# A change to a kernel

A Trainium2 kernel in raw Bass. Each change is traced through the code before it is run; then its result is given, and at the end why.

## The inputs

From the reference program:

~~~python
D_MODEL = 1024
BATCH = 1
SEQ = 2048
DEPTH = 2
GRID_W = 64
CTX_LEN = 256
D_MIX = D_MODEL
HEAD_DIM = 64
ATT_W = D_MIX // 2
N_HEADS = ATT_W // HEAD_DIM
N_KV_HEADS = 2
GQA_GROUP = N_HEADS // N_KV_HEADS
KV_W = N_KV_HEADS * HEAD_DIM
CONV_W = D_MIX // 4
FOUR_W = D_MIX - ATT_W - CONV_W
FOUR_HEADS = 4
FOUR_HEAD_DIM = FOUR_W // FOUR_HEADS
CONV_K = 31
WINDOW = 128
BLOCK = 128
ROPE_BASE = 10000.0
EPS = 1e-6
NEG_INF = -1e30
SPLITS = (ATT_W, KV_W, KV_W, ATT_W, CONV_W, CONV_W, CONV_W, FOUR_W, FOUR_W)
IN_W = ATT_W + 2 * KV_W + ATT_W + 3 * CONV_W + 2 * FOUR_W
DEPTH_2 = 1
D_INNER = 2 * D_MODEL
CONV_WIDTH = 4
LRU_WIDTH = D_INNER // 4
LRU_HEADS = 8
LRU_HEAD_DIM = LRU_WIDTH // LRU_HEADS
LRU_C = 8.0
HG_WIDTH = D_INNER // 4
HG_HEAD_DIM = 128
HG_HEADS = HG_WIDTH // HG_HEAD_DIM
HG_CHUNK = 64
SSD_WIDTH = D_INNER // 2
SSD_HEAD_DIM = 64
SSD_HEADS = SSD_WIDTH // SSD_HEAD_DIM
SSD_GROUPS = 2
SSD_STATE = 128
SSD_CHUNK = 128
N_IN = sum(SPLIT_SIZES)
def setup_inputs(seed=0):
    out = dict(first_inputs(seed))
    for name, value in second_inputs(seed + 1).items():
        if name != "x":
            out[name + "_2"] = value
    return out
def setup_inputs(seed=0):
    import zlib
    import numpy as np
    out = dict(_drawn_inputs(seed))
    spreads = {}
    factors = {'b_ada': 2.789,
     'norm_g': 8.0,
     'attn_sink': 8.0,
     'conv_b': 8.0,
     'conv_ln_g': 8.0,
     'conv_ln_b': 8.0,
     'b_four': 8.0,
     'ssd_conv_b_2': 2.704,
     'ssd_d_2': 8.0,
     'ssd_norm_w_2': 2.96}
    for name, (base, spread) in spreads.items():
        noise = np.random.default_rng([zlib.crc32(name.encode()), seed]).standard_normal(out[name].shape)
        drawn = base * np.exp(spread * noise) if base else spread * noise
        out[name] = __import__('jax').numpy.asarray(drawn.astype(out[name].dtype))
    for name, factor in factors.items():
        out[name] = (out[name] * factor).astype(out[name].dtype)
    return out
~~~

## The kernel

This version passes the check below. Parts that the changes do not touch are left out, as marked.

~~~python
from contextlib import ExitStack
import numpy as np
import concourse.bass as bass
import concourse.mybir as mybir
F32 = mybir.dt.float32
BF16 = mybir.dt.bfloat16
F32R = mybir.dt.float32r
I32 = mybir.dt.int32
ALU = mybir.AluOpType
ACT = mybir.ActivationFunctionType
AX = mybir.AxisListType
ds = bass.ds
# ... lines 13 to 18 left out
CH = 512
# ... lines 20 to 24 left out
NKV = 2
GQ = NH // NKV
# ... lines 27 to 32 left out
SW = 1024
SH = 16
SG = 2
# ... lines 36 to 38 left out
def wait(eng, sem, value):
    if not (isinstance(value, int) and value <= 0):
        eng.wait_ge(sem, value)
# ... lines 42 to 77 left out
def bcast(ap, n, axis=1):
    a = ap.unsqueeze(axis)
    shape = list(a.shape)
    shape[axis] = n
    return a.broadcast_to(shape)
def modulations(nc, name, sets, inputs):
# ... lines 84 to 89 left out
    with Stage(nc, name) as s:
# ... lines 91 to 98 left out
        turned, eye, done = s.sem("turned"), s.sem("eye"), s.sem("done")
# ... lines 100 to 134 left out
        def _(act):
# ... lines 136 to 140 left out
            for u in range(STEPS):
                if u < NU:
                    act.wait_ge(mm_done, u + 1)
                    wait(act, turned, u - 1)
# ... lines 145 to 151 left out
                if a is not None:
# ... lines 153 to 158 left out
                    nc.scalar.activation(rs[:, a % 2, 0:W], rs[:, a % 2, 0:W], ACT.Exp, scale=-0.5).then_inc(inverted, 1)
        @block.tensor
        def _(pe):
# ... lines 162 to 164 left out
            def turn(u):
# ... lines 166 to 173 left out
                tr.then_inc(turned, 1)
# ... lines 175 to 192 left out
        def _(dve):
# ... lines 194 to 205 left out
            def mods(m):
                cond, w, b, g, mod, gain, ncond = sets[m]
                dve.wait_ge(turned, (m + 1) * NC)
# ... lines 209 to 223 left out
def project(nc, name, h, N, w, runs, source, tables=None, taps4=None, glu=None, taps31=None):
# ... lines 225 to 237 left out
    with Stage(nc, name) as s:
# ... lines 239 to 266 left out
        swapped, turned, led, parted = s.sem("swapped"), s.sem("turned"), s.sem("led"), s.sem("parted")
# ... lines 268 to 271 left out
        def tiles(eng, body, ahead=None, only=None):
# ... lines 273 to 282 left out
            for r, (kind, count, out, scale) in enumerate(runs):
# ... lines 284 to 287 left out
                if only is None or group == only:
                    start = 0
                    if pairs or at == 0:
                        for q in range(min(2, count)):
                            tile(at, q, kind, q, out, n0 + q, scale, last=final and count == q + 1)
                        start = 1
                    end = pairs - (1 if final and count % 2 == 0 else 0)
                    if end > start:
                        with eng.Fori(start, end, 1) as i:
                            for q in range(2):
                                tile(i + at, q, kind, i * 2 + q, out, i * 2 + (n0 + q), scale)
                    if end < pairs and pairs > 1:
                        for q in range(2):
                            n = (pairs - 1) * 2 + q
                            tile(at + pairs - 1, q, kind, n, out, n0 + n, scale, last=q == 1)
                    if count % 2 and (at or count > 1):
                        tile(at + pairs, 0, kind, count - 1, out, n0 + count - 1, scale, last=True)
# ... lines 305 to 307 left out
        def _(sp):
# ... lines 309 to 320 left out
            def load(kind, it, q, n, out, nth, scale):
# ... lines 322 to 333 left out
        def _(pe):
# ... lines 335 to 349 left out
            def products(kind, it, q, n, out, nth, scale):
# ... lines 351 to 364 left out
        def _(act):
            def lead(it, q):
                if soon and isinstance(it, int) and (it, q) == (1, 0):
                    heads()
                act.wait_ge(w_in[q], it * 16 + 16)
                wait(act, mm_done, it * 2 + (q - 1))
                nc.scalar.activation(wp[:, q, 0], wt[:, q], ACT.Copy).then_inc(led, 1)
            def heads():
                for c in range(NCH):
                    for k in range(KT):
                        act.wait_ge(scaled, c * KT + k + 1)
                        nc.scalar.activation(h[:, 0, k, c * W:(c + 1) * W], xs[c % 2][:, k], ACT.Identity, bias=shift[:, k:k + 1]).then_inc(headed, 1)
            def empty(kind, it, q, n, out, nth, scale):
                t = it * 2 + q
                if isinstance(t, int) and t == 0 and not soon:
                    heads()
# ... lines 381 to 388 left out
                if kind == "decay":
# ... lines 390 to 392 left out
                    nc.scalar.activation(ob[:, q], ps[:, q, :N], ACT.Sigmoid, scale=-1.0)
                    e1 = ub[:, q, 0:N]
                    nc.scalar.activation(e1, ps[:, q, :N], ACT.Abs).then_inc(absd, 1)
                    for n, (fn, scale, bias) in enumerate(((ACT.Exp, -1.0, 0.0), (ACT.Ln, 1.0, 1.0))):
                        act.wait_ge(absd, nth * 3 + (n + 1))
                        nc.scalar.activation(e1, e1, fn, scale=scale, bias=bias).then_inc(absd, 1)
# ... lines 399 to 406 left out
                elif kind in ("conv", "conv_silu"):
                    nc.scalar.activation(ub[:, q, TAPS - 1:], ps[:, q, :N], ACT.Copy).then_inc(emptied, 1)
# ... lines 409 to 412 left out
                else:
                    if not (isinstance(it, int) and it <= kept):
                        act.wait_ge(stored[q], it * 16 - kept * 16)
                    nc.scalar.activation(ob[:, q], ps[:, q, :N], kind, scale=scale).then_inc(emptied, 1)
# ... lines 417 to 421 left out
        def _(dve):
# ... lines 423 to 441 left out
            def conv4(kind, it, q, n, out, nth, scale):
# ... lines 443 to 452 left out
            def decay(kind, it, q, n, out, nth, scale):
# ... lines 454 to 470 left out
            def multiply(kind, it, q, n, out, nth, scale):
# ... lines 472 to 485 left out
            def turn(kind, it, q, n, out, nth, scale):
# ... lines 487 to 489 left out
                for c in range(NCH):
                    cc = slice(c * W, (c + 1) * W)
                    m = nth * NCH + c
                    wait(dve, turned, m * 3 - 3)
                    nc.vector.stream_shuffle(rot[:, c % 2], ps[:, q, cc], swap).then_inc(swapped, 1)
                    stt(ob[:, q, cc], ps[:, q, cc], scale, cs[:, 0, cc], ALU.mult, ALU.mult).then_inc(turned, 1)
                    dve.wait_ge(swapped, m + 1)
                    stt(rot[:, c % 2], rot[:, c % 2], scale, cs[:, 1, cc], ALU.mult, ALU.mult).then_inc(turned, 1)
                    dve.wait_ge(turned, m * 3 + 2)
                    nc.vector.tensor_tensor(ob[:, q, cc], ob[:, q, cc], rot[:, c % 2], ALU.add).then_inc(turned, 1)
                dve.wait_ge(turned, nth * 3 * NCH + 3 * NCH)
# ... lines 501 to 505 left out
        def _(pool):
# ... lines 507 to 509 left out
            def store(kind, it, q, n, out, nth, scale):
# ... lines 511 to 530 left out
def context_keys(nc, name, N, source, wk_d, wv_d, k_out, v_out):
    x_d, row_d, gain, shift = source
    NT, KH = N // P, KT // 2
    with Stage(nc, name) as s:
# ... lines 535 to 564 left out
        def _(act):
            for i in range(2):
                act.wait_ge(w_in[i], 16)
                nc.scalar.activation(wp[:, i, 0], wt[:, i], ACT.Copy).then_inc(led, 1)
# ... lines 569 to 571 left out
            for i in range(2):
                act.wait_ge(mm_done, i + 1)
                nc.scalar.activation(ob[:, i], ps[:, i, 0:N], ACT.Copy).then_inc(emptied, 1)
# ... lines 575 to 601 left out
def attention(nc, name, N, q_d, kc_d, vc_d, sink_d, gate_d, out_d, k_d=None, v_d=None, mask_d=None):
# ... lines 603 to 617 left out
    with Stage(nc, name) as s:
# ... lines 619 to 629 left out
        psS, psT, psO = s.ps("S", [P, 2, 2 * CH]), s.ps("T", [P, 2, CH]), s.ps("O", [P, 2, CH])
# ... lines 631 to 635 left out
        turned, led, freed, summed, gated, signed = (
            s.sem(x) for x in ("turned", "led", "freed", "summed", "gated", "signed"))
# ... lines 638 to 686 left out
        def _(pool):
# ... lines 688 to 703 left out
            def widen(b):
                pool.wait_ge(inverted, b + 1)
                pool.wait_ge(qparted, 2 * min(b + 2, NB))
                wait(pool, turned, (b - 2) * TU + SPREAD + 1)
                pool.tensor_copy(wide[:, b % 2], bcast(rden[:, b % 2], HD, 2)).then_inc(widened, 1)
# ... lines 709 to 723 left out
        def _(pe):
# ... lines 725 to 740 left out
            def turn(b, u):
# ... lines 742 to 747 left out
                tr.then_inc(turned, 1)
# ... lines 749 to 759 left out
            def spread(b):
# ... lines 761 to 765 left out
                tr.then_inc(turned, 1)
# ... lines 767 to 779 left out
        def _(act):
            def key_heads(p):
                c0, c1 = cuts[p]
                act.wait_ge(k_in[p], 32)
                nc.scalar.activation(kA[:, :, c0:c1], kf[:, :, c0:c1], ACT.Copy).then_inc(kled, 1)
            def query_heads(b, half):
# ... lines 786 to 788 left out
                nc.scalar.activation(qs[:, b % 2, part], qf[:, b % 2, part], ACT.Copy).then_inc(qled, 1)
            def exps(b, hh):
                n = b * NH + hh
                act.wait_ge(maxed, n + 1)
                if hh == 0:
                    wait(act, turned, (b - 2) * TU + place(U - 1) + 1)
                nc.scalar.activation(prob[:, b % 2, hh], psS[:, n % 2, S0:S0 + NK], ACT.Exp, bias=nm[:, b % 2, hh:hh + 1], scale=-1.0,
# ... lines 796 to 799 left out
            def heads(b, u):
                n, m = b * TU + place(u), b * U + u
                act.wait_ge(turned, n + 1)
                wait(act, summed, m - 3)
                nc.scalar.activation(pT[:, m % 4, 0], psT[:, n % 2], ACT.Copy).then_inc(led, 1)
            def value_heads(g):
                act.wait_ge(v_in, 32 if win else 16)
                nc.scalar.activation(vs[:, :, 0, 2 * g * HD:(2 * g + 1) * HD], vf[:, :, g * HD:(g + 1) * HD], ACT.Copy).then_inc(vled, 1)
# ... lines 808 to 821 left out
            for t in range(STEPS):
                b, u = divmod(t, SL)
                if u < U and b < NB:
                    heads(b, u)
# ... lines 826 to 834 left out
        def _(dve):
# ... lines 836 to 840 left out
            def maxima(b, hh):
# ... lines 842 to 848 left out
                nc.vector.tensor_tensor_reduce(out=S, in0=S, in1=m, scale=1.0, scalar=nsink[:, 1, hh:hh + 1],
# ... lines 850 to 866 left out
            def scale_gate(b):
                n = b * TU + SPREAD
                dve.wait_ge(turned, n + 1)
# ... lines 870 to 913 left out
def fourier(nc, name, N, u_d, tab_d, headtab_d, wf_d, bf_d, gate_d, out_d):
# ... lines 915 to 926 left out
    with Stage(nc, name) as s:
# ... lines 928 to 946 left out
        NORM = 1.0 / np.sqrt(N * FH)
# ... lines 948 to 969 left out
        def _(dve):
# ... lines 971 to 978 left out
            add, sub, mul = ALU.add, ALU.subtract, ALU.mult
# ... lines 980 to 982 left out
            else:
# ... lines 984 to 1000 left out
                stt(gr[:, 2], t8[:, 2], r, d(0), mul, add)
                stt(gr[:, 6], t8[:, 2], -r, d(0), mul, add)
                stt(gi[:, 2], t8[:, 3], -r, d(2), mul, sub)
                stt(gi[:, 6], t8[:, 3], -r, d(2), mul, add).then_inc(bins, 1)
# ... lines 1005 to 1008 left out
                for pair in ((1, 3), (5, 7)):
                    for m in (1, 2, 3):
                        for k in pair:
                            co, si = float(np.cos(np.pi * m * k / 8)), float(np.sin(np.pi * m * k / 8))
                            step(stt(gr[:, k], pq[:, m - 1], co, t8[:, 8] if m == 1 else gr[:, k], mul, add))
                            s4 = int(round(np.sin(np.pi * k / 2)))
                            if m == 1:
                                step(stt(gi[:, k], pq[:, m + 2], -si, t8[:, 12], mul, sub if s4 > 0 else add))
                            else:
                                step(stt(gi[:, k], pq[:, m + 2], -si, gi[:, k], mul, add))
# ... lines 1019 to 1030 left out
            for c in range(NCH):
                for m in range(2):
# ... lines 1033 to 1036 left out
                    stt(ob[:, c % 2, m, :W], psW[:, k % 4, :W], bf[:, m:m + 1], gate[:, m, c * W:(c + 1) * W], add, mul).then_inc(gated, 1)
        @block.scalar
        def _(act):
            act.wait_ge(wdone, 1)
            for cs in range(2):
                for ct in range(2):
                    last = nc.scalar.activation(wcs[:, cs, ct], psW[:, 2 * cs + ct, 0:C2], ACT.Copy,
                                                scale=float(NORM if cs == 0 else -NORM))
# ... lines 1045 to 1087 left out
def tokens_conformer(nc, name, h, N, w, NW, outs, y, lg_d, lb_d, gate_d, out_d):
# ... lines 1089 to 1092 left out
    with Stage(nc, name) as s:
# ... lines 1094 to 1171 left out
        def _(act):
# ... lines 1173 to 1186 left out
            for k in range(KT):
                act.wait_ge(w_in[k % NWB], 16 * (k // NWB + 1))
                nc.scalar.activation(wp[:, 0, k], wt[:, k % NWB], ACT.Copy).then_inc(led, 1)
# ... lines 1190 to 1193 left out
            for t in range(max(NT, 3 * NCH + 2)):
                if t < NT:
# ... lines 1196 to 1198 left out
                    nc.scalar.activation(ob[:, t % 4], ps[:, t % 4, :NW], ACT.Copy).then_inc(emptied, 1)
# ... lines 1200 to 1234 left out
def project_out(nc, name, N, y_d, w_d, gate, x_d, KY, out_d, row_d=None, middle=None, base=None, last_gain=None, y_gain=None, later=None):
# ... lines 1236 to 1248 left out
    with Stage(nc, name) as s:
# ... lines 1250 to 1323 left out
        def _(act):
            def weights(u):
# ... lines 1326 to 1328 left out
                nc.scalar.activation(wp[:, u % NW, 0], wt[:, u % 2], ACT.Copy).then_inc(led, 1)
            def piece(c, p):
# ... lines 1331 to 1333 left out
                if y_gain is None:
                    nc.scalar.activation(y[:, c % 2, 0, p * KP:(p + 1) * KP], yr[:, m % 2], ACT.Copy).then_inc(yled, 1)
                    return
                for i in range(KP):
                    k = p * KP + i
                    ins = nc.scalar.activation(y[:, c % 2, 0, k], yr[:, m % 2, i], ACT.Copy, scale=y_gain[:, k:k + 1])
                ins.then_inc(yled, 1)
            def root(c):
# ... lines 1342 to 1347 left out
                nc.scalar.activation(rs[:], rs[:], ACT.Exp, scale=-0.5).then_inc(rooted if middle or last_gain else finished, 1)
            def root_again(c):
# ... lines 1350 to 1352 left out
                nc.scalar.activation(tm[:], tm[:], ACT.Exp, scale=-0.5).then_inc(rooted, 1)
# ... lines 1354 to 1472 left out
        def _(dve):
# ... lines 1474 to 1528 left out
            def modulation(j):
                dve.wait_ge(mw_in[j % NMW], 16 * (j // NMW + 1))
                dve.wait_ge(silued, m_n)
                for n in range(m_n):
                    wait(dve, dotted, j * m_n + n)
                    out = mw[:, j % NMW] if products is None else products[:]
                    nc.vector.tensor_tensor_reduce(out=out, in0=mw[:, j % NMW], in1=mc[:, n], scale=1.0, scalar=0.0,
# ... lines 1536 to 1573 left out
def tokens_lru(nc, name, h, N, w, NW, out, x_d, wa_d, ba_d, wx_d, bx_d, lam_d, gate_d, out_d):
# ... lines 1575 to 1578 left out
    with Stage(nc, name) as s:
        wt, wp = s.sb("w", [P, 2, NW]), s.sb("wp", [P, 2, KT, NW], F32R)
        ob = s.sb("ob", [P, 2, NW])
        A, R, I, T = (s.sb(n, [P, 2, HN]) for n in ("A", "R", "I", "T"))
# ... lines 1583 to 1646 left out
        def _(act):
            def empty(t):
# ... lines 1649 to 1651 left out
                nc.scalar.activation(ob[:, t % 2], ps[:, t % 4, :NW], ACT.Copy).then_inc(emptied, 1)
            def head(k):
                act.wait_ge(w_in[k % 2], 16 * (k // 2 + 1))
                nc.scalar.activation(wp[:, 0, k], wt[:, k % 2], ACT.Copy).then_inc(led, 1)
# ... lines 1656 to 1658 left out
            nc.scalar.activation(z[:, 0], z[:, 1], ACT.Exp, scale=-1.0).then_inc(small, 1)
# ... lines 1660 to 1662 left out
            for u in range(U):
# ... lines 1664 to 1671 left out
                nc.scalar.activation(T[:, q], R[:, q], ACT.Tanh, scale=dec[:, 1, k:k + 1])
                nc.scalar.activation(R[:, q], R[:, q], ACT.Exp, scale=dec[:, 0, k:k + 1]).then_inc(expd, 1)
# ... lines 1674 to 1744 left out
def mixers(nc, name, q_d, k_d, cum_d, kc_d, v_d, hgate_d, mask_d, hout_d,
           x_d, z_d, dt_d, bias_d, alog_d, skip_d, tri_d, neg_d, sel_d, rows_d, sout_d):
    N, H = SEQ, HGH
    C = N // P
# ... lines 1749 to 1752 left out
    SHG = SH // SG
    HP = SW // SH
# ... lines 1755 to 1757 left out
    with Stage(nc, name) as s:
        hq, hk = (s.sb(n, [P, 3, H, P]) for n in ("q", "k"))
        both = s.sb("cum", [P, 3 * 2 * H * P + P])
        hkc, hc = (both[:, 0:3 * 2 * H * P].rearrange("p (d w h t) -> p d w h t", d=3, w=2, h=H)[:, :, w] for w in range(2))
        X, S = s.sb("X", [P, 2, NX, H, P]), s.sb("S", [P, 2, H, P])
# ... lines 1763 to 1767 left out
        E, L = s.sb("E", [P, 4, GT, P]), s.sb("L", [P, 2, SHG, P])
        CB, Btok = s.sb("CB", [P, 2, P]), s.sb("Btok", [P, 2, P])
        xdt, xw = s.sb("xdt", [P, 2, SHG, HP]), s.sb("xw", [P, 2, SHG, HP])
        t1, xD, o = s.sb("t1", [P, GT, P]), s.sb("xD", [P, 2, GT, P]), s.sb("o", [P, 4, GT, P])
        sq, rs, state = s.sb("sq", [P, 2, GT, P]), s.sb("rs", [P, P]), s.sb("state", [P, SG, SHG, HP])
# ... lines 1773 to 1775 left out
        dt, dA, ctok, wdt, dec, tmp = (s.sb(n, [P, C, SH]) for n in ("dt", "dA", "ctok", "wdt", "dec", "tmp"))
# ... lines 1777 to 1781 left out
        psB, psX, psM, psY = (s.ps(n, [P, CH]) for n in ("psB", "psX", "psM", "psY"))
        const_in, dt_in, sel_in, mask_in, set_up, eye = (s.sem(n) for n in ("const_in", "dt_in", "sel_in", "mask_in", "set_up", "eye"))
        rounded, filled = s.sem("rounded"), s.sem("filled")
        turned_dt, small, dts, cums, rowsT, row_hi, row_nc, row_lo, row_set = (
            s.sem(n) for n in ("turned_dt", "small", "dts", "cums", "rowsT", "row_hi", "row_nc", "row_lo", "row_set"))
# ... lines 1787 to 1792 left out
        crossed, turned, spread, expd, moved, widened, xtimed, weighted, etimed = (
            s.sem(n) for n in ("crossed", "turned", "spread", "expd", "moved", "widened", "xtimed", "weighted", "etimed"))
        intered, scaled, skipped, yed, joined, mixed, gated, squared, summed, logged, rooted, normed = (
            s.sem(n) for n in ("intered", "scaled", "skipped", "yed", "joined", "mixed", "gated", "squared", "summed", "logged", "rooted", "normed"))
        updated, decayed, stated = (s.sem(n) for n in ("updated", "decayed", "stated"))
# ... lines 1798 to 1820 left out
        def _(sp):
# ... lines 1822 to 1833 left out
            def uload(u):
                c, g, r = u // 2, u % 2, u % 4
                wait(sp, gated, u - 3)
                wait(sp, updated, u - 3)
# ... lines 1838 to 1853 left out
            def eload(u):
# ... lines 1855 to 1857 left out
                for w in range(2):
                    src = rows_d[2, g * SHG:(g + 1) * SHG, at(c)].rearrange("(a w) t -> w a t", w=2)[w]
                    sp.dma_start(E[w * HP:(w + 1) * HP, r], src.unsqueeze(0).broadcast_to([HP, GT, P])).then_inc(e_in[r], 16)
# ... lines 1861 to 1892 left out
        def _(pool):
# ... lines 1894 to 1916 left out
            def widen(u, j):
                pool.wait_ge(moved, u + 1)
                pool.wait_ge(expd, 2 * u + j + 1)
                part = L[:, u % 2, 4 * j:4 * j + 4]
                tt(part, part, bcast(CB[:, u % 2], 4), ALU.mult).then_inc(widened, 1)
            def gate(u):
                pool.wait_ge(mixed, u + 1)
                tt(o[:, u % 4], o[:, u % 4], zb[:, u % 4], ALU.mult).then_inc(gated, 1)
            def store(u):
                c, g = u // 2, u % 2
                pool.wait_ge(normed, u + 1)
                pool.dma_start(sout_d[g * GT:(g + 1) * GT, :, at(c)].rearrange("a p t -> p a t"), o[:, u % 4]).then_inc(s_out[u % 4], 16)
            def hstore(c):
                pool.wait_ge(hscaled, c + 1)
                pool.dma_start(hout_d[:, :, at(c)].rearrange("h p t -> p h t"), ho[:, c % 2]).then_inc(h_out[c % 2], 16)
            for n in range(NM):
                product(0, n)
            for T in range(TICKS + 1):
                u, lv = unit(T), levels(T)
                back = unit(T - 1)
                ahead = lambda i: product(lv[i][0] + 1, lv[i][1]) if lv[i] and lv[i][0] + 1 < C else None
                if unit(T - 3) is not None:
                    store(unit(T - 3))
                if late(T - 1) is not None:
                    hstore(late(T - 1))
                ahead(0)
                if u is not None:
                    widen(u, 0)
                ahead(1)
                if back is not None:
                    gate(back)
                if u is not None:
                    widen(u, 1)
                ahead(2)
                ahead(3)
            for r in range(4):
                pool.wait_ge(s_out[r], 16 * (U // 4))
            for r in range(2):
                pool.wait_ge(h_out[r], 16 * (C // 2))
        @block.scalar
        def _(act):
            def hexps(c, n):
                q, d = c % 2, c % 3
                if n < LEVELS:
                    act.wait_ge(differed, c * LEVELS + n + 1)
                    x = X[:, q, n].rearrange("p h t -> p (h t)").rearrange("p (g b m) -> p g b m", b=2, m=P >> (n + 1))
                    k, w = (x[:, :, b, 0] if n == LEVELS - 1 else x[:, :, b] for b in range(2))
                    nc.scalar.activation(k, k, ACT.Exp, scale=-1.0)
                    nc.scalar.activation(w, w, ACT.Exp).then_inc(hexpd, 1)
                    return
                act.wait_ge(h_in[d], 64 * (c // 3 + 1))
                wait(act, houted, c - 1)
                nc.scalar.activation(X[:, q, LEVELS], hc[:, d], ACT.Exp).then_inc(hexpd, 1)
                for h in range(H):
                    ins = nc.scalar.activation(X[:, q, LEVELS + 1, h], hkc[:, d, h], ACT.Exp, scale=-1.0, bias=hc[:, d, h, P - 1:P])
                ins.then_inc(hexpd, 1)
                wait(act, hstated, c - 1)
                nc.scalar.activation(last[:, q], hc[:, d, :, P - 1], ACT.Exp).then_inc(hexpd, 1)
            def keys(c):
                act.wait_ge(kturned, c + 1)
                wait(act, hupdated, c)
                nc.scalar.copy(ktok[:], psK[:]).then_inc(kmoved, 1)
            def hsquare(c):
                act.wait_ge(hgated, c + 1)
                wait(act, hsummed, c)
                nc.scalar.activation(hsq[:].rearrange("p h t -> p (h t)"), psO[:], ACT.Square).then_inc(hsquared, 1)
            def hroot(c):
                act.wait_ge(hsummed, c + 1)
                wait(act, hscaled, c)
                nc.scalar.activation(hrs[:], psM[:, 3 * P:4 * P], ACT.Ln, bias=eps[:, 0:1]).then_inc(hlogged, 1)
                act.wait_ge(hlogged, c + 1)
                nc.scalar.activation(hrs[:], hrs[:], ACT.Exp, scale=-0.5).then_inc(hrooted, 1)
            def spreads(u):
                act.wait_ge(e_in[u % 4], 32 * (u // 4 + 1))
                nc.scalar.activation(E[:, u % 4], E[:, u % 4], ACT.Exp, scale=-1.0).then_inc(etimed, 1)
            def exps(u, j):
                act.wait_ge(spread, 2 * u + j + 1)
                wait(act, yed, u - 1)
                nc.scalar.activation(L[:, u % 2, 4 * j:4 * j + 4].rearrange("p h t -> p (h t)"), psB[:], ACT.Exp).then_inc(expd, 1)
            def moves(u):
                act.wait_ge(turned, u + 1)
                wait(act, widened, 2 * (u - 1))
# ... lines 1999 to 2004 stand in the diff
                wait(act, joined, u - 1)
                for a in range(GT):
                    ins = nc.scalar.activation(xD[:, u % 2, a], xs[:, u % 4, a], ACT.Copy, scale=skip[:, g * GT + a:g * GT + a + 1])
                ins.then_inc(skipped, 1)
            def square(u):
                act.wait_ge(gated, u + 1)
                wait(act, summed, u - 1)
                nc.scalar.activation(sq[:, u % 2], o[:, u % 4], ACT.Square).then_inc(squared, 1)
            def root(u):
                act.wait_ge(summed, u + 1)
                wait(act, normed, u)
                nc.scalar.activation(rs[:], psM[:, 2 * P:3 * P], ACT.Ln, bias=eps[:, 0:1]).then_inc(logged, 1)
                act.wait_ge(logged, u + 1)
                nc.scalar.activation(rs[:], rs[:], ACT.Exp, scale=-0.5).then_inc(rooted, 1)
            def row_heads(r):
                cc = slice(r * CH, (r + 1) * CH)
                act.wait_ge(rowsT, r + 1)
                act.wait_ge(filled, 3)
                nc.scalar.activation(A[0:SH, cc], (psY, psB)[r % 2][0:SH], ACT.Copy, scale=-1.0).then_inc(row_hi, 1)
            def row_rests(r):
                cc = slice(r * CH, (r + 1) * CH)
                act.wait_ge(row_lo, r + 1)
                nc.scalar.activation(A[32:32 + SH, cc], lrow[:, r % 2], ACT.Copy).then_inc(row_set, 1)
            nc.scalar.preload_act_table_set("natural_log_exp_and_others")
            for n in range(3):
                hexps(0, n)
            act.wait_ge(const_in, 80)
            nc.scalar.activation(alog[:], alog[:], ACT.Exp).then_inc(small, 1)
            act.wait_ge(dts, 1)
            nc.scalar.activation(tmp[:], dt[:], ACT.Abs).then_inc(small, 1)
            act.wait_ge(small, 2)
            nc.scalar.activation(tmp[:], tmp[:], ACT.Exp, scale=-1.0).then_inc(small, 1)
            act.wait_ge(small, 3)
            nc.scalar.activation(tmp[:], tmp[:], ACT.Ln, bias=1.0).then_inc(small, 1)
            for n in range(3, LEVELS + 1):
                hexps(0, n)
            act.wait_ge(sel_in, 32)
            for b in range(2):
                nc.scalar.activation(Bm[:, b].rearrange("r q t -> r (q t)"), L[0:ROWS].rearrange("p a h t -> p (a h t)"), ACT.Copy).then_inc(filled, 1)
            nc.scalar.activation(A[:].rearrange("r (b t) -> r b t", b=4), bcast(xdt[0:ROWS, 0].rearrange("p h e -> p (h e)"), 4), ACT.Copy).then_inc(filled, 1)
            act.wait_ge(eye, 2)
            nc.scalar.activation(identR[:], ident[:], ACT.Copy)
            nc.scalar.activation(negR[:], neg[:], ACT.Copy).then_inc(rounded, 1)
            act.wait_ge(set_up, 6)
            act.wait_ge(filled, 3)
            for T in range(TICKS + 1):
                u, lv = unit(T), levels(T)
                back = unit(T - 1)
                ahead = lambda i: hexps(lv[i][0] + 1, lv[i][1]) if lv[i] and lv[i][0] + 1 < C else None
                if T == 0:
                    act.wait_ge(dts, 5)
                    nc.scalar.activation(wdt[:], wdt[:], ACT.Exp).then_inc(small, 1)
                    nc.scalar.activation(dec[:].rearrange("p c h -> p (c h)"), psM[:, 0:C * SH], ACT.Exp).then_inc(small, 1)
                    row_heads(0)
                    row_heads(1)
                if T == 1:
                    row_heads(2)
                    row_heads(3)
                if u is not None:
                    spreads(u)
# ... lines 2065 to 2070 stand in the diff
                    exps(u, 1)
                ahead(1)
                if T < 2:
                    row_rests(2 * T + 1)
                if tail(T) is not None:
                    hsquare(tail(T))
                if T % 2 == 1 and T < 2 * C:
                    keys(T // 2)
                if u is not None:
                    skips(u)
                if back is not None:
                    square(back)
                ahead(2)
                if unit(T - 2) is not None:
                    root(unit(T - 2))
                if late(T) is not None:
                    hroot(late(T))
                ahead(3)
        @block.vector
        def _(dve):
            ts, tt, stt = nc.vector.tensor_scalar, nc.vector.tensor_tensor, nc.vector.scalar_tensor_tensor
            mul, add, sub = ALU.mult, ALU.add, ALU.subtract
            def difference(c, n):
                if n >= LEVELS:
                    return
                q, d = c % 2, c % 3
                if n == 0:
                    dve.wait_ge(h_in[d], 64 * (c // 3 + 1))
                    wait(dve, houted, c - 1)
                m, size = P >> (n + 1), H * P
                terms = both[:, d * 2 * size:d * 2 * size + 2 * (size + m)].rearrange("p (b s) -> p b s", b=2)[:, :, 0:size]
                terms = terms.rearrange("p b (g r) -> p b g r", r=2 * m)[:, :, :, 0:m].rearrange("p b g m -> p g b m")
                edge = both[:, (d * 2 + 1) * size:(d * 2 + 2) * size].rearrange("p (g r) -> p g r", r=2 * m)[:, :, m - 1:m]
                x = X[:, q, n].rearrange("p h t -> p (h t)").rearrange("p (g b m) -> p g b m", b=2, m=m)
                tt(x, terms, edge.unsqueeze(3).broadcast_to([P, size // (2 * m), 2, m]), sub).then_inc(differed, 1)
            def pick(c, n):
                dve.wait_ge(levelled, c * NM + n + 1)
                wait(dve, houted, c - 1)
                wait(dve, picked, c * NM + n)
                if n < LEVELS:
                    chosen = queries(bcast(mask[:, n], H), n)
                    nc.vector.copy_predicated(queries(S[:, c % 2], n), chosen, scores(n)).then_inc(picked, 1)
                    return
                nc.vector.copy_predicated(S[:, c % 2], bcast(mask[:, n], H), psL[:, n % 2].rearrange("p (h t) -> p h t", h=H)).then_inc(picked, 1)
            def hgates(c):
                dve.wait_ge(houted, c + 1)
                dve.wait_ge(hg_in[c % 2], 16 * (c // 2 + 1))
                wait(dve, h_out[c % 2], 16 * (c // 2))
                tt(ho[:, c % 2], psO[:].rearrange("p (h t) -> p h t", h=H), hgate[:, c % 2], mul).then_inc(hgated, 1)
            def hupdate(c):
                dve.wait_ge(hupdated, c + 1)
                dve.wait_ge(hexpd, (c + 1) * NE)
                wait(dve, hstated, c)
                for h in range(H):
                    ins = stt(hstate[:, c % 2, h], hstate[:, 1 - c % 2, h], last[:, c % 2, h:h + 1], psK[:, h * P:(h + 1) * P], mul, add)
                ins.then_inc(hstated, 1)
            def hscale(c):
                dve.wait_ge(hrooted, c + 1)
                tt(ho[:, c % 2], ho[:, c % 2], bcast(hrs[:], H), mul).then_inc(hscaled, 1)
            def heads(t, u):
                return t[:, u // 2, u % 2 * SHG:(u % 2 + 1) * SHG]
            def xtimes(u):
                dve.wait_ge(turned, u + 1)
# ... lines 2134 to 2141 stand in the diff
                wait(dve, s_out[u % 4], 16 * (u // 4))
                y = o[:, u % 4]
                tt(y, psY[:].rearrange("p (a t) -> p a t", a=GT), xD[:, u % 2], add).then_inc(joined, 1)
                dve.wait_ge(joined, u + 1)
                tt(y, y, t1[:], add).then_inc(mixed, 1)
            def scale(u):
                dve.wait_ge(intered, u + 1)
                dve.wait_ge(etimed, u + 1)
                wait(dve, mixed, u)
                tt(t1[:], psY[:].rearrange("p (a t) -> p a t", a=GT), E[:, u % 4], mul).then_inc(scaled, 1)
            def norm(u):
                dve.wait_ge(rooted, u + 1)
                tt(o[:, u % 4], o[:, u % 4], bcast(rs[:], GT), mul).then_inc(normed, 1)
            def advance(u):
                g = u % 2
                dve.wait_ge(intered, u + 1)
                wait(dve, stated, u - 1)
                tt(state[:, g], state[:, g], bcast(heads(dec, u), HP, 2), mul).then_inc(decayed, 1)
                dve.wait_ge(decayed, u + 1)
                dve.wait_ge(updated, u + 1)
                tt(state[:, g], state[:, g], psX[:].rearrange("p (h e) -> p h e", h=SHG), add).then_inc(stated, 1)
            def row_full(r):
                dve.wait_ge(row_hi, r + 1)
                if r >= 2:
                    dve.wait_ge(row_set, r - 1)
                    dve.wait_ge(row_out[r - 2], 48)
                cc = slice(r * CH, (r + 1) * CH)
                ts(nrow[:, r % 2], (psY, psB)[r % 2][0:SH], -1.0, None, mul).then_inc(row_nc, 1)
                dve.wait_ge(row_nc, r + 1)
                tt(lrow[:, r % 2], nrow[:, r % 2], A[0:SH, cc].bitcast(F32), sub).then_inc(row_lo, 1)
            nc.vector.memset(S[:], 0.0).then_inc(set_up, 1)
            nc.vector.memset(hstate[:], 0.0).then_inc(set_up, 1)
            nc.vector.memset(state[:], 0.0).then_inc(set_up, 1)
            nc.vector.memset(ones[:], 1.0).then_inc(set_up, 1)
            nc.vector.memset(mean[:], 1.0 / (GT * P)).then_inc(set_up, 1)
            nc.vector.memset(eps[:], EPS).then_inc(set_up, 1)
            for n in range(3):
                difference(0, n)
            dve.wait_ge(const_in, 80)
            dve.wait_ge(turned_dt, 1)
            tt(dt[:], psX[:, 0:C * SH].rearrange("p (c h) -> p c h", h=SH), bcast(bias[:], C), add).then_inc(dts, 1)
            for n in range(3, LEVELS):
                difference(0, n)
            dve.wait_ge(dts, 1)
            dve.wait_ge(small, 4)
            stt(dt[:], dt[:], 0.0, tmp[:], ALU.max, add).then_inc(dts, 1)
            dve.wait_ge(dts, 2)
            stt(dA[:], dt[:], -1.0, bcast(alog[:], C), mul, mul).then_inc(dts, 1)
            dve.wait_ge(set_up, 6)
            dve.wait_ge(mask_in, 16)
            dve.wait_ge(cums, 1)
            nc.vector.tensor_copy(ctok[:].rearrange("p c h -> p (c h)"), psX[:, C * SH:2 * C * SH]).then_inc(dts, 1)
            dve.wait_ge(dts, 4)
            tt(wdt[:].rearrange("p c h -> p (c h)"), psM[:, 0:C * SH], ctok[:].rearrange("p c h -> p (c h)"), sub).then_inc(dts, 1)
            for T in range(TICKS + 1):
                u, lv = unit(T), levels(T)
                back = unit(T - 1)
                def hg(i):
                    if lv[i]:
                        c, n = lv[i]
                        pick(c, n)
                        if c + 1 < C:
                            difference(c + 1, n)
                hg(0)
                if T < 2:
                    row_full(2 * T)
                if T == 0:
                    dve.wait_ge(small, 5)
                    tt(wdt[:], wdt[:], dt[:], mul).then_inc(dts, 1)
                    dve.wait_ge(dts, 6)
                    dve.wait_ge(small, 6)
                if tail(T) is not None:
                    hgates(tail(T))
                    hupdate(tail(T))
                if u is not None:
                    xtimes(u)
                hg(1)
                if T < 2:
                    row_full(2 * T + 1)
                if back is not None:
                    join(back)
                hg(2)
                if u is not None:
                    scale(u)
                    advance(u)
                hg(3)
                if unit(T - 2) is not None:
                    norm(unit(T - 2))
                if late(T) is not None:
                    hscale(late(T))
        @block.tensor
        def _(pe):
            mm = nc.tensor.matmul
            def level(c, n):
                q, d = c % 2, c % 3
                if n < LEVELS:
                    pe.wait_ge(hmult, c * NM + n + 1)
                else:
                    pe.wait_ge(h_in[d], 64 * (c // 3 + 1))
                wait(pe, picked, c * NM + n - 1)
                for h in range(H):
                    if n < LEVELS:
                        ins = mm(scores(n)[:, h], X[:, q, n, h], queries(X[:, q, n], n)[:, h], start=True, stop=True)
                    else:
                        ins = mm(psL[:, n % 2, h * P:(h + 1) * P], hk[:, d, h], hq[:, d, h], start=True, stop=True)
                ins.then_inc(levelled, 1)
            def keys(c):
                pe.wait_ge(hexpd, c * NE + LEVELS + 2)
                wait(pe, hstated, c)
                for h in range(H):
                    ins = nc.tensor.transpose(psK[:, h * P:(h + 1) * P], X[:, c % 2, LEVELS + 1, h], ident[:])
                ins.then_inc(kturned, 1)
            def output(c):
                q = c % 2
                pe.wait_ge(picked, (c + 1) * NM)
                pe.wait_ge(hmult, (c + 1) * NM)
                pe.wait_ge(v_in[q], 16 * (c // 2 + 1))
                wait(pe, hstated, c)
                wait(pe, hsquared, c)
                for h in range(H):
                    out = psO[:, h * P:(h + 1) * P]
                    mm(out, v[:, q, h * P:(h + 1) * P], S[:, q, h], start=True, stop=False)
                    ins = mm(out, hstate[:, 1 - q, h], X[:, q, LEVELS, h], start=False, stop=True)
                ins.then_inc(houted, 1)
                pe.wait_ge(kmoved, c + 1)
                for h in range(H):
                    ins = mm(psK[:, h * P:(h + 1) * P], ktok[:, h * P:(h + 1) * P], v[:, q, h * P:(h + 1) * P], start=True, stop=True)
                ins.then_inc(hupdated, 1)
            def turn(u):
                r = u % 4
                pe.wait_ge(u_in[r], 64 * (u // 4 + 1))
                wait(pe, moved, u)
                if u >= 3:
                    pe.wait_ge(logged, u - 2)
                if late(u + LAG - 1) is not None:
                    pe.wait_ge(hlogged, late(u + LAG - 1) + 1)
                mm(psM[:, 0:P], Bt[:, r], Ct[:, r], start=True, stop=True)
                nc.tensor.transpose(psM[:, P:2 * P], Bt[:, r], ident[:])
                wait(pe, stated, u)
                for a in range(GT):
                    ins = nc.tensor.transpose(psX[:, a * P:(a + 1) * P], xs[:, r, a], ident[:])
                ins.then_inc(turned, 1)
            def exponents(u, j):
                c, g = u // 2, u % 2
                pe.wait_ge(b_in[c % 2], 16 * (c // 2 + 1))
                wait(pe, expd, 2 * u + j)
                mm(psB[:], A[:, at(c)], Bm[:, c % 2, 2 * g + j], start=True, stop=False)
                mm(psB[:], identR[:], bcast(negR[:], 4), start=False, stop=True).then_inc(spread, 1)
            def inside(u):
                pe.wait_ge(widened, 2 * u + 2)
                pe.wait_ge(xtimed, u + 1)
                pe.wait_ge(scaled, u + 1)
                for h in range(SHG):
                    rows = slice(h % 2 * HP, h % 2 * HP + HP)
                    ins = mm(psY[rows, h // 2 * P:(h // 2 + 1) * P], xdt[:, u % 2, h], L[:, u % 2, h], start=True, stop=True)
                ins.then_inc(yed, 1)
            def between(u):
                wait(pe, joined, u)
                wait(pe, stated, u - 1)
                for a in range(GT):
# ... lines 2302 to 2307 stand in the diff
            def total(u):
                pe.wait_ge(squared, u + 1)
                for a in range(GT):
                    ins = mm(psM[:, 2 * P:3 * P], mean[:], sq[:, u % 2, a], start=(a == 0), stop=(a == GT - 1))
                ins.then_inc(summed, 1)
            def htotal(c):
                pe.wait_ge(hsquared, c + 1)
                for h in range(H):
                    ins = mm(psM[:, 3 * P:4 * P], mean[:], hsq[:, h], start=(h == 0), stop=(h == H - 1))
                ins.then_inc(hsummed, 1)
            def rows(r):
                if r >= 2:
                    pe.wait_ge(row_nc, r - 1)
                for i in range(4):
                    ins = nc.tensor.transpose((psY, psB)[r % 2][0:SH, i * P:(i + 1) * P], ctok[:, 4 * r + i], ident[:])
                ins.then_inc(rowsT, 1)
            pe.wait_ge(eye, 2)
            pe.wait_ge(dt_in, 16)
            for c in range(C):
                ins = nc.tensor.transpose(psX[:, c * SH:(c + 1) * SH], dtT[:, c * P:(c + 1) * P], ident[0:SH, 0:SH])
            ins.then_inc(turned_dt, 1)
            pe.wait_ge(set_up, 6)
            pe.wait_ge(const_in, 80)
            pe.wait_ge(dts, 3)
            mm(psX[:, C * SH:2 * C * SH], tri[:], dA[:].rearrange("p c h -> p (c h)"), start=True, stop=True)
            mm(psM[:, 0:C * SH], ones[:], dA[:].rearrange("p c h -> p (c h)"), start=True, stop=True).then_inc(cums, 1)
            for T in range(TICKS + 1):
                u, lv = unit(T), levels(T)
                back = unit(T - 1)
                if lv[0]:
                    level(*lv[0])
                if T < 2:
                    if T == 0:
                        pe.wait_ge(dts, 4)
                    rows(2 * T)
                    rows(2 * T + 1)
                if T == 1:
                    pe.wait_ge(small, 6)
                    pe.wait_ge(rounded, 1)
                if tail(T) is not None:
                    output(tail(T))
                if u is not None:
                    if u == 0:
                        pe.wait_ge(row_nc, 4)
                        pe.wait_ge(row_set, 4)
                    turn(u)
                    exponents(u, 0)
                if lv[1]:
                    level(*lv[1])
                if T % 2 == 1 and T < 2 * C:
                    keys(T // 2)
                if back is not None:
                    inside(back)
                if lv[2]:
                    level(*lv[2])
                if u is not None:
                    exponents(u, 1)
                if u is not None:
                    pe.wait_ge(moved, u + 1)
                if unit(T - 2) is not None:
                    wait(pe, logged, unit(T - 2))
                if T >= 3:
                    wait(pe, hlogged, min(T // 2 - 1, C))
                if late(T) is not None:
                    htotal(late(T))
                if unit(T - 2) is not None:
                    total(unit(T - 2))
                if u is not None:
                    between(u)
                    update(u)
                if lv[3]:
                    level(*lv[3])
def load_constants(nc, loads, one, zeros):
    with Stage(nc, "init") as s:
        z = s.sb("z", [P, P])
        loaded, zeroed, padded = s.sem("loaded"), s.sem("zeroed"), s.sem("padded")
        block = s.block()
        @block.vector
        def _(dve):
            nc.vector.memset(one, 1.0)
# ... lines 2388 to 2397 left out
def program(nc, t, out):
# ... lines 2399 to 2401 left out
    with ExitStack() as keep:
# ... lines 2403 to 2418 left out
        for l in range(DEPTH):
# ... lines 2420 to 2422 left out
            for part in ("c", ""):
# ... lines 2424 to 2430 left out
                with ExitStack() as mixer:
                    cy = mixer.enter_context(nc.sbuf_tensor(f"cy{n}", [P, 2, N], F32))
                    with nc.sbuf_tensor(f"h{n}", [P, 2, KT, N], F32R) as h:
                        q, u = dram(f"q{n}", [4, P, N]), dram(f"u{n}", [N // P, P, 2 * P])
                        gates, y = dram(f"gates{n}", [8, P, N]), dram(f"y{n}", [8, P, N])
                        turn = ACT.Copy if part else "rope"
# ... lines 2437 to 2450 left out
                fourier(nc, f"four{n}", N, u, t[f"fourier{N}"], t["heads"], t["w_four"][l], t["b_four"][l], gates[6:8], y[6:8])
# ... lines 2452 to 2464 left out
        with nc.sbuf_tensor("h_2", [P, 2, KT, SEQ], F32R) as h:
            project(nc, "in_2", h, SEQ, t["w_in_2"], [("conv", 4, ax, 1.0), ("conv_silu", 12, xbc, 1.0), ("decay", 4, (hk, hcum, hkc), 1.0),
                                                      (ACT.Silu, 20, gates, 1.0), (ACT.Copy, 1, dt, 1.0)],
# ... lines 2468 to 2484 left out
    before, after = np.where(r >= q, 0.0, -NEG), np.where(r <= q, 0.0, -NEG)
# ... lines 2486 to 2532 left out
def head_order():
    heads = [g * GQ + j for j in range(GQ) for g in range(NKV)]
    return np.concatenate([np.arange(h * HD, (h + 1) * HD) for h in heads])
def layout(a):
# ... lines 2537 to 2543 left out
    t = {
# ... lines 2545 to 2556 left out
        "rope": rope_tables(), "window": window_masks(), "heads": head_table(),
# ... lines 2558 to 2588 left out
~~~

## The check

Each version is built for the chip and then run in the instruction-level simulator with its race detector on. The run must end, and the outputs must be finite and agree with the reference within bounds. A version can fail by a data race, a semaphore race, a deadlock, NaN or inf, wrong values, a read of memory that it has not written, or a refusal by the build. The simulator fills memory that was never written with NaN and refuses most reads of bytes that still belong to an earlier tile.

## Change 1, to the kernel above

~~~diff
--- before.py
+++ after.py
@@ -1999,6 +1999,15 @@
                 nc.scalar.copy(CB[:, u % 2], psM[:, 0:P])
                 wait(act, updated, u - 1)
                 nc.scalar.copy(Btok[:, u % 2], psM[:, P:2 * P]).then_inc(moved, 1)
+            def weigh(u):
+                c, g = u // 2, u % 2
+                act.wait_ge(turned, u + 1)
+                act.wait_ge(dts, 6)
+                wait(act, updated, u - 1)
+                for h in range(SHG):
+                    n = g * SHG + h
+                    ins = nc.scalar.activation(xw[:, u % 2, h], psX[:, h * HP:(h + 1) * HP], ACT.Copy, scale=wdt[:, c, n:n + 1])
+                ins.then_inc(weighted, 1)
             def skips(u):
                 g = u % 2
                 act.wait_ge(u_in[u % 4], 64 * (u // 4 + 1))
@@ -2065,6 +2074,8 @@
                     exps(u, 0)
                     moves(u)
                 ahead(0)
+                if u is not None:
+                    weigh(u)
                 if T < 2:
                     row_rests(2 * T)
                 if u is not None:
@@ -2134,8 +2145,6 @@
                 x = psX[:].rearrange("p (h e) -> p h e", h=SHG)
                 wait(dve, yed, u - 1)
                 tt(xdt[:, u % 2], x, bcast(heads(dt, u), HP, 2), mul).then_inc(xtimed, 1)
-                wait(dve, updated, u - 1)
-                tt(xw[:, u % 2], x, bcast(heads(wdt, u), HP, 2), mul).then_inc(weighted, 1)
             def join(u):
                 dve.wait_ge(yed, u + 1)
                 dve.wait_ge(skipped, u + 1)
@@ -2302,6 +2311,7 @@
                     ins = mm(psY[:, a * P:(a + 1) * P], state[:, u % 2, 2 * a:2 * a + 2].rearrange("p h e -> p (h e)"), Ct[:, u % 4], start=True, stop=True)
                 ins.then_inc(intered, 1)
             def update(u):
+                pe.wait_ge(xtimed, u + 1)
                 pe.wait_ge(weighted, u + 1)
                 pe.wait_ge(moved, u + 1)
                 mm(psX[:], Btok[:, u % 2], xw[:, u % 2].rearrange("p h e -> p (h e)"), start=True, stop=True).then_inc(updated, 1)
~~~

### Trace

1. The diff, hunk by hunk.
   - Hunk 1 adds ACT `weigh(u)`. It waits `turned`, `dts` 6 and `updated`, reads `psX` and `wdt`, writes `xw[:, u % 2]` in eight pieces, and increments `weighted`.
   - Hunk 2 calls `weigh(u)` on ACT after `ahead(0)` and before `row_rests` and `exps(u, 1)`.
   - Hunk 3 drops from DVE `xtimes(u)` the wait on `updated` and the `xw` product with its `weighted` increment.
   - Hunk 4 adds `pe.wait_ge(xtimed, u + 1)` in `update(u)`, which rewrites `psX`.

2. Shapes and operands. SH = 16 and SG = 2, so SHG = 8; HP = SW // SH = 64. For h = 0 the piece is `psX[:, 0:64]`, for h = 7 it is `psX[:, 448:512]`; together they cover all 512 columns of the bank. `heads(wdt, u)` was chunk `u // 2`, heads `u % 2 * 8` onward. The new index gives u = 0: c 0, n 0..7; u = 17: c 8, n 8..15; u = 31: c 15, n 8..15. These are the same numbers. The scale is a [P, 1] fp32 SBUF operand, and ScalarE may read PSUM and write SBUF. Copy with a per-partition scale computes the former product. Values and legality close.

3. Is `wdt` final when ACT reads it? ACT writes the exponential at T = 0 with `small` 5. DVE waits for 5, runs `tt(wdt[:], wdt[:], dt[:], mul).then_inc(dts, 1)`, and that is the sixth `dts` increment (bias add, softplus, dA, ctok, difference, product). All six come from DVE. `act.wait_ge(dts, 6)` closes the read. No later printed line rewrites `wdt`.

4. Is `xw` reused too early? The slot `u % 2` was last read by `update(u - 2)`, whose completion brings `updated` to u - 1. `wait(act, updated, u - 1)` is skipped for u = 0 and 1, is 1 for u = 2, and 30 for u = 31. This closes. The eight activations write disjoint columns. The increment rides on the last, and the ScalarE queue is strict FIFO, so `weighted` u + 1 covers all eight. Only ACT now increments `weighted`, so no second source can meet the PE wait.

5. Removed DVE wait on `updated`: it protected `xw`, which DVE no longer writes. `xdt` keeps `wait(dve, yed, u - 1)`, and `inside(u - 2)` brings `yed` to u - 1. Closed.

6. Write after read on `psX`. `update(u)` overwrites the bank after both `xtimed` u + 1 and `weighted` u + 1, so both readers have finished. Next `turn(u + 1)` waits `stated` u + 1, reached after `advance(u)` reads the update. ACT's reads of unit u ended before `update(u)` on the same in-order PE stream. At u = 0, 1, 2 and 31 the chain is the same. PE against each reader is closed.

7. Cycle? The definition of `unit` is left out, but `turn(0)` waits `row_set` 4, so on the passing order unit 0 starts only after the ticks that issue `row_rests(3)`. In a middle tick, u = 10, ACT does `exps(10, 0)`, `moves(10)`, `ahead(0)`, `weigh(10)`. The last waits `turned` 11, which `moves(10)` has already needed, and `updated` 9, likewise needed there. `dts` 6 needs DVE's T = 0 work, which needs `small` 5, issued by ACT at T = 0. So `weigh` brings no wait that can hang. PE in `update(10)` waits `xtimed` 11; DVE needs `turned` 11 and `yed` 9 for that, both from earlier PE instructions. No cycle arises.

8. Reader against reader on `psX`. DVE runs
   `dve.wait_ge(turned, u + 1)` ... `tt(xdt[:, u % 2], x, ...)`, with `x = psX[:]`.
   ACT runs
   `act.wait_ge(turned, u + 1)` ... `nc.scalar.activation(xw[:, u % 2, h], psX[:, h * HP:(h + 1) * HP], ...)`.
   Does anything order the two? DVE's other wait is `yed` u - 1, a PE increment. ACT's others are `dts` 6, constant after T = 0, and `updated` u - 1. ACT never waits `xtimed`, and DVE never waits `weighted`. Before `weigh(u)`, ACT performs `moves(u)` (`turned`, `widened`) and hexps in `ahead(0)`, which may wait `differed` for a later chunk; DVE issues that `difference(c + 1, n)` in `hg(0)`, before `xtimes(u)`. So even that wait does not cover the `xdt` product. Both instructions can run between `turned` u + 1 and `update(u)`.

9. Does read against read matter? Both cover 128 partitions, so all four quadrants, and `psX` is [P, 512] fp32, 2048 bytes, exactly one bank. The Trainium skill's PSUM page says that two different engines on one bank × quadrant at the same time raise PSUM_COLLISION, a ScalarE read with a VectorE read included, with wrong data for the readers. It asks for a semaphore guard by bank × quadrant. The first such pair is u = 0, and it recurs for all 32 units.

10. Could timing keep them apart? For u = 0 DVE may be released by `turned` 1 directly and streams 512 fp32 elements from PSUM at one per cycle, over 500 ns. ACT first does `exps(0, 0)`, two small copies and any lookahead exponential. That is a delay, not an edge; a delayed DVE after picks or `hgates`/`hupdate` meets ACT's reads instead. The waits in `update(u)` order only PE after each.

11. Same-bank habits of the surrounding stage. `hsquare` reads `psO` only after `hgated`, the end of DVE's read of it. `row_full` reads `psY`/`psB` only after `row_hi`, the end of ACT's read. `dec` is read from `psM` after `dts` 5, the end of DVE's read. The printed pairs of ACT and DVE readers of one bank are thus all ordered; the old `xtimes` had both products on one queue. The new pair has no such edge.

12. Other banks touched by moved timing: `exps(u, 1)` comes later on ACT, but `exponents` waits `expd` before reusing `psB`; `row_rests` touches SBUF only. Nothing further appears.

13. Weighing. Values, `wdt`, slot reuse, counts and progress all close. What stays open is the concurrent ACT and DVE reading of the one `psX` bank after `turned`, a bank conflict without an ordering edge, first at u = 0. The forecast is a failure as a data race of the bank-conflict kind; the remaining doubt is whether the detector reports two reads that nothing orders.

Verdict before the run: it fails with a data race (chance of passing: 30 in 100).

### Result

The version failed with a data race.

~~~text
PsumBankConflict: PSUM bank conflict (core 0): Activation READ(mix_psX) and the earlier DVE READ(mix_psX) both use PSUM bank 5, partitions 0-31, and nothing orders them: the earlier instruction is DVE instruction #2471 and engine Activation is only synchronized with DVE instructions through #2465.
Prior Instruction I-28338 : DVE TensorTensor wait:S[mix_turned]>=1 out=[dt.float32@mix_xdt_set:[[1024, 128], [1, 512]]] in=[dt.float32@mix_psX_set:[[512, 128], [1, 512]], dt.float32@mix_dt_set:[[256, 128], [1, 8], [0, 64]]] op=AluOpType.mult  update:S[mix_xtimed]++1
Current Instruction I-26457 : ACT Activation wait:S[mix_dts]>=6 out=[dt.float32@mix_xw_set:[[1024, 128], [1, 64]]] in=[dt.float32@mix_psX_set:[[512, 128], [1, 64]], 0, dt.float32@mix_wdt_set:[[256, 128], [1, 1]], 0] func=ActivationFunctionType.Copy 
~~~

## Trying a fix

Step 8 found it: the message's `mix_psX` pair is DVE's `xdt` product, released by `turned` 1, so u = 0, and the first 64-column piece of ACT's `weigh(0)`, which waits `dts` 6. ACT is synchronized with DVE through #2465 only, and the product is #2471.

~~~diff
--- before.py
+++ after.py
@@ -2004,4 +2004,5 @@
                 act.wait_ge(turned, u + 1)
                 act.wait_ge(dts, 6)
+                act.wait_ge(xtimed, u + 1)
                 wait(act, updated, u - 1)
                 for h in range(SHG):
~~~

`xtimed` u + 1 comes with the end of DVE's read, so ACT's eight pieces follow it in every unit, and `update(u)` still waits for both. The new risk is a cycle. Before `xtimes(u)` DVE needs only PE work queued ahead of `turn(u)` or `inside(u - 2)`, and ACT work queued before `weigh(u)`; for `hexpd` that rests likely on the omitted `levels` and `tail`. No second bank pair shows, so a pass is expected. Chance of passing: 90 in 100.

The patched version passed the check.

The run confirms that `act.wait_ge(xtimed, u + 1)` removes the conflict without a deadlock in the simulator; the patched version was not run on a chip. The patch cures the fault and keeps the product on ACT. The two reads no longer overlap, and ACT's work queued behind `weigh(u)` now also waits for the `xdt` product. A DVE wait on `weighted` before the `xdt` product is another place, untried. The forecast's "only PE work" leaves out `turn(u)` and the waits on `h_in`, `hg_in` and `h_out`; its `hexpd` point guesses at left-out lines.

## Why change 1 failed

The message supplies the rule that two such reads must be ordered. The Trainium skill's PSUM page agrees: ScalarE and VectorE reads overlapping on one bank and quadrant raise `PSUM_COLLISION` and can return wrong data. Before the change both reads sat on the DVE queue, so no two engines met there. Nothing in change 1 keeps the two reads from overlapping on a chip, where it was not run.

The trace in hindsight. Step 8 decided it, by finding that ACT never waits for `xtimed` and DVE never for `weighted`; step 9 added the rule for two readers of one bank. Both hold. Step 8's bound on the lookahead wait also fits the message. The doubt left in step 13, whether the detector reports two unordered reads, is settled: it does. The patched version's pass bears out steps 2 to 6 on values, slot reuse and counts in the simulator. It also bears out step 7's finding that `weigh` closes no cycle, since the patch keeps all of change 1's waits and only adds one.

To carry over. When a change puts accesses to one PSUM bank and quadrant on two engines, two reads included, look for an order between the two accesses, by a direct semaphore wait or by a chain through another engine. A shared wait on the producer and a later wait by the next writer do not order two readers.
